# A change to a kernel

A Trainium2 kernel in raw Bass. Each change is traced through the code before it is run; then its result is given, and at the end why.

## The inputs

From the reference program:

~~~python
D_MODEL = 1024
BATCH = 1
SEQ = 1024
DEPTH = 1
CHUNK = 64
CONV_CH = D_MODEL // 2
CONV_WIDTH = 31
RET_HEADS = 8
RET_DV = (D_MODEL // 2) // RET_HEADS
RET_DK = RET_DV // 2
D_MIX = CONV_CH + RET_HEADS * RET_DV
N_MEM = 256
XATTN_HEADS = 4
XATTN_HEAD_DIM = D_MODEL // XATTN_HEADS
D_FF = 4 * D_MODEL
ROPE_BASE = 10000.0
EPS = 1e-6
IN_SPLITS = (CONV_CH, CONV_CH, RET_HEADS * RET_DK, RET_HEADS * RET_DK, RET_HEADS * RET_DV, RET_HEADS * RET_DV)
D_IN = sum(IN_SPLITS)
GRID_W = 64
CTX_LEN = 256
N_HEADS = 8
N_KV_HEADS = 2
HEAD_DIM = 64
GQA_GROUP = N_HEADS // N_KV_HEADS
ATT_WIDTH = N_HEADS * HEAD_DIM
KV_WIDTH = N_KV_HEADS * HEAD_DIM
CONV_WIDTH_2 = D_MODEL - ATT_WIDTH
CONV_GROUPS = 8
CONV_K = 3
WINDOW = 128
BLOCK = 128
ROPE_THETA = 10000.0
N_EXPERTS = 16
EC_CAPACITY_FACTOR = 2
D_EXPERT = 1024
IN_WIDTH = ATT_WIDTH + 2 * KV_WIDTH + 3 * CONV_WIDTH_2
_drawn_inputs = setup_inputs
def setup_inputs(seed=0):
    out = dict(first_inputs(seed))
    for name, value in second_inputs(seed + 1).items():
        if name != "x":
            out[name + "_2"] = value
    return out
def setup_inputs(seed=0):
    import zlib
    import numpy as np
    out = dict(_drawn_inputs(seed))
    spreads = {}
    factors = {'norm_mix_w': 2.868,
     'conv_b': 3.204,
     'conv_ln_w': 5.297,
     'conv_ln_b': 6.616,
     'ret_gn_w': 6.232,
     'norm_xattn_w': 8.0,
     'norm_mem_w': 8.0,
     'norm_mlp_w': 3.073,
     'ctx_2': 3.867,
     'b_ada_2': 4.615,
     'sink_2': 8.0,
     'g_ffn_2': 3.066}
    for name, (base, spread) in spreads.items():
        noise = np.random.default_rng([zlib.crc32(name.encode()), seed]).standard_normal(out[name].shape)
        drawn = base * np.exp(spread * noise) if base else spread * noise
        out[name] = __import__('jax').numpy.asarray(drawn.astype(out[name].dtype))
    for name, factor in factors.items():
        out[name] = (out[name] * factor).astype(out[name].dtype)
    return out
~~~

## The kernel

This version passes the check below. Parts that the changes do not touch are left out, as marked.

~~~python
from contextlib import ExitStack
import numpy as np
import concourse.bass as bass
from concourse import mybir
from concourse.alu_op_type import AluOpType as ALU
ACT = mybir.ActivationFunctionType
F32 = mybir.dt.float32
F32R = mybir.dt.float32r
BF16 = mybir.dt.bfloat16
I32 = mybir.dt.int32
U32 = mybir.dt.uint32
AX = mybir.AxisListType.X
P = 128
S = 1024
D = 1024
NT = S // P
# ... lines 17 to 28 left out
AH_, AD = 8, 64
CTX = 256
# ... lines 31 to 48 left out
def shape_constants():
# ... lines 50 to 56 left out
    tok = np.arange(S)
# ... lines 58 to 67 left out
    for h in range(HR):
        m = g[h] ** np.abs(i[:, None] - i[None, :]) * ((i[:, None] // 64) <= (i[None, :] // 64))
        r[:, RM + h * P:RM + (h + 1) * P] = m * scale
        rows = slice(32 * (h % 4), 32 * (h % 4) + 32)
# ... lines 72 to 77 left out
def build(nc, x, mem, positions, norm_mix_w, w_in, conv_w, conv_b, conv_ln_w, conv_ln_b, ret_gn_w, w_out,
# ... lines 79 to 82 left out
    xsave_d = nc.dram_tensor("x_between_blocks", (S, D), F32, kind="Internal").ap()
    h2_d = nc.dram_tensor("expert_tokens", (S, D), F32, kind="Internal").ap()
    acc_d = nc.dram_tensor("expert_sums", (S, D), F32, kind="Internal").ap()
    BASE = 16512
    K = 1024
    O_RAW, O_WH, O_WL = BASE, BASE + 16 * K, BASE + 32 * K
    O_AH, O_AL = BASE + 48 * K, BASE + 80 * K
    O_R = BASE + 112 * K
    O_S = O_R + 80 * K + 512
    O_T = O_S + 7 * K + 256
    def at(name, shape, dt, off):
        return nc.alloc_sbuf_tensor_at(name, shape, dt, offset=off)
# ... lines 95 to 97 left out
    AH = at("act_hi", [P, 8, S], F32R, O_AH)
    AL = at("act_lo", [P, 8, S], F32R, O_AL)
# ... lines 100 to 108 left out
    VT = at("vectors_T", [P, 4, 37], F32, o); o += 608
# ... lines 110 to 122 left out
    U = at("conv_in", [P, 4, S + PADT], F32, O_R)
    YC = at("conv_out", [P, 4, S], F32, O_R + 16 * K + 512)
    QK = at("ret_qk", [P, NT, 512], F32, O_R + 32 * K + 512)
    V = at("ret_v", [P, NT, 512], F32, O_R + 48 * K + 512)
    G = at("ret_gate", [P, NT, 512], F32, O_R + 64 * K + 512)
    SQ = at("conv_squares", [P, 4, S], F32, O_R)
    CH = at("conv_hi", [P, 4, S], F32R, O_R + 16 * K + 512)
    CL = at("conv_lo", [P, 4, S], F32R, O_R)
# ... lines 131 to 139 left out
    STATE = at("ret_state", [P, 2, 256], F32, o_state)
    RGQ = at("ret_columns", [P, 6], F32, o_state + 2048)
    VS = at("ret_v_mean", [P, 2, 8], F32, o_state + 2048 + 64)
# ... lines 143 to 149 left out
    SDL = at("conv_ln_rstd", [P, S], F32, o); o += 4096
# ... lines 151 to 154 left out
    QBD = at("ret_q_heads", [P, 2, 4, P], F32, o); o += 4096
    QX = at("ret_q_decayed", [P, 2, 2, P], F32, o); o += 2048
    KZ = at("ret_k_decayed", [P, 2, 256], F32, o); o += 2048
    ST = at("ret_scores", [P, 8, P], F32, o); o += 4096
    TKV = at("ret_kv", [P, 2, 256], F32, o); o += 2048
    assert o <= O_AL + 16 * K
    MTH = at("mem_hi", [P, 8, MEM], F32R, O_R + 16 * K)
    MTL = at("mem_lo", [P, 8, MEM], F32R, O_R + 24 * K)
    MX = at("mem_rows", [P, 2, D], F32, O_T)
    CTH = at("ctx_hi", [P, 8, CTX], F32R, O_R)
    CTL = at("ctx_lo", [P, 8, CTX], F32R, O_R + 8 * K)
    CX = at("ctx_rows", [P, 2, D], F32, O_R + 16 * K + 512)
    CSQ = at("ctx_squares", [P, D], F32, O_R)
    CSC = at("ctx_scale_row", [P, D], F32, O_R + 8 * K)
    QT = at("x_q_T", [P, 8, S], F32, O_R)
    XM = at("x_max", [P, 16, 2], F32, O_R + 32 * K)
    XL = at("x_sum", [P, 16, 2], F32, O_R + 32 * K + 128)
    KX = at("x_k_T", [P, 8, MEM], F32, O_R + 32 * K + 512)
    VX = at("x_v", [P, 2, D], F32, O_R + 40 * K + 512)
    PX = at("x_probs", [P, 2, 512], F32, O_T)
    PT = at("x_probs_T", [P, 2, 4, P], F32, O_T + 4 * K)
    UH = at("hidden_hi", [P, 4, S], F32R, O_R)
    UL = at("hidden_lo", [P, 4, S], F32R, O_R + 16 * K)
    UF = at("hidden_f32", [P, 2, 512], F32, O_T)
    ADR = at("ada_w", [P, 2, 2, 512], F32, O_R + 32 * K + 512)
    ADS = at("ada_sums", [P, 2, 2, 512], F32, O_R + 40 * K + 512)
    MODB = at("mod_out", [66, 2, 512], F32, O_T + 4 * K)
    GF = at("gain_row_final", [P, D], F32, O_T + 4 * K)
    JUNK = at("squares_row", [P, D], F32, O_T)
    GC = at("ctx_gain_row", [P, D], F32, O_R + 24 * K + 512)
    SHC = at("ctx_shift_row", [P, D], F32, O_R + 28 * K + 512)
    QR = at("rotated", [P, 2, 512], F32, O_T)
    RT2 = at("rotary_tmp", [P, 4, 256], F32, O_T + 4 * K)
# ... lines 188 to 194 stand in the diff
    U2 = at("short_conv_in", [P, 4, S + 2], F32, O_R)
    C2 = at("short_conv_out", [P, 4, S], F32, O_R + 16 * K + 512)
    o = O_R + 73 * K + 512
    RLX = at("w_inverse_sums", [P, 4, 2, AD], F32, o); o += 2048
    M2 = at("w_max", [P, 64], F32, o); o += 256
    NM2 = at("w_minus_max", [P, 64], F32, o); o += 256
    L2 = at("w_sum", [P, 64], F32, o); o += 256
    ES2 = at("w_sink_exp", [P, 64], F32, o); o += 256
    RLT = at("w_inverse_sums_T", [P, 512], F32, o); o += 2048
    assert o <= O_S
    P2 = at("w_probs", [P, 2, 640], F32, O_T)
    OTN = at("w_out_T", [P, 512], F32, O_T + 5 * K)
    PT4 = at("w_probs_T", [P, 2, 5, 4, P], F32, O_R + 8 * K)
    GT1 = at("gate_row1", [P, D], F32, O_R)
    SCT = at("scale_row", [P, D], F32, O_R + 4 * K)
    T1 = at("gated", [P, 2, 512], F32, O_T)
    HTR = at("router_in_T", [P, 2, 8, P], F32, O_R + 8 * K)
    o = O_R + 20 * K
    WR = at("router_w", [P, 8, NE], F32, o); o += 512
    RST = at("router_stats", [P, 4, 8], F32, o); o += 128
    REX = at("router_exp", [P, 2, NE], F32, o); o += 128
    SOT = at("slot_of_token", [P, NT, NE], F32, o); o += 512
    RSEL = at("token_and_gate", [P, NT, NE, 5], BF16, o); o += 1280
    IOTA = at("slot_numbers", [P, CAP], F32, o); o += 512
    GGS = at("chosen", [P, NE, 5], F32, o); o += 320
    TIDF = at("chosen_token", [P, NE], F32, o); o += 64
    GVT = at("chosen_gate", [P, NE], F32, o); o += 64
    assert o <= O_R + 23 * K + 512
# ... lines 223 to 252 left out
    with ExitStack() as stack:
        def sem(name):
            return stack.enter_context(nc.semaphore(name))
# ... lines 256 to 258 left out
        nm_sd, nm_xn, nm_tp, nm_hi, nm_lo = (sem(s) for s in ("nm_sd", "nm_xn", "nm_tp", "nm_hi", "nm_lo"))
# ... lines 260 to 275 left out
        CONV_ORDER = [(0, "b", 0), (0, "a", 0), (1, "b", 0), (1, "a", 0), (0, "b", 1), (0, "a", 1), (1, "b", 1), (1, "a", 1),
                      (2, "b", 0), (2, "a", 0), (2, "b", 1), (2, "a", 1), (3, "b", 0), (3, "a", 0), (3, "b", 1), (3, "a", 1)]
        T_C = [plan(1, "a" if part == "b" else "d") for _, part, _ in CONV_ORDER][0]
        T_QK, T_V, T_G = plan(8, "d"), plan(8, "a"), plan(8, "a")
# ... lines 280 to 336 left out
        def split_hi(b, off=0, width=512, js=range(4)):
            for j in js:
# ... lines 339 to 345 left out
                nc.scalar.activation(WH[:, 2 * j:2 * j + 2, 0:width], raw[:, half, 2 * (j % 2):2 * (j % 2) + 2, 0:width],
                                     ACT.Copy).then_inc(w_hi, 1)
# ... lines 348 to 359 left out
        def tok(t):
            return slice(t * P, (t + 1) * P)
# ... lines 362 to 381 left out
        def gemm_features(b, n0, before=None, after=None, off=0):
# ... lines 383 to 399 left out
        def gemm_pair(b, n0, col, begins, ends, after=None):
# ... lines 401 to 421 left out
        def norm_rows(i, src, shift=None, gain=GAIN, dst=None):
            nc.vector.wait_ge(nm_sd, i + 1)
            dlink(nc.vector.reciprocal(RS[:, i:i + 1], SD[:, i:i + 1]))
            xn = XN[:, i % 2, :] if dst is None else dst
# ... lines 426 to 430 left out
            r.then_inc(nm_xn, 1)
        def norm_transpose(i, banks=4, free=None, src=None):
            nc.tensor.wait_ge(nm_xn, i + 1)
# ... lines 434 to 441 left out
        def norm_hi(i, dst):
            for hb in range(2):
                q = 2 * i + hb
                nc.scalar.wait_ge(nm_tp, q + 1)
                nc.scalar.activation(dst[:, 4 * hb:4 * hb + 4, :], BK[4 + q % 4][:, :].rearrange("p (c n) -> p c n", c=4),
                                     ACT.Copy).then_inc(nm_hi, 1)
        def norm_lo(i, hi, dst):
            for hb in range(2):
                q = 2 * i + hb
                nc.vector.wait_ge(nm_hi, q + 1)
                nc.vector.tensor_tensor(dst[:, 4 * hb:4 * hb + 4, :],
                                        BK[4 + q % 4][:, :].rearrange("p (c n) -> p c n", c=4),
                                        hi[:, 4 * hb:4 * hb + 4, :], ALU.subtract).then_inc(nm_lo, 1)
        def query_rows(t):
            return QRT[:, (t + 4) % NT, :].rearrange("p (h f) -> p h f", f=AD)
        def query_parts(t, kv):
            hi, lo = (slice(0, AD), slice(AD, P)) if kv == 0 else (slice(AD, P), slice(0, AD))
            return QST[:, t % 2, 4 * kv:4 * kv + 4, hi], QST[:, t % 2, 4 * kv:4 * kv + 4, lo]
# ... lines 460 to 516 left out
            gemm_tokens(b + 1, n0 + 8, after=lambda t: norm_transpose(ni + t - 1) if t >= 1 else None)
        N_MIX, N_XAT, N_MEM, N_MLP = 0, 8, 16, 18
        N_B2, N_CTX, N_EXP = 26, 34, 36
        ADA_COLS = 6 * D // 512
        ADA_BOTH = 2
        ada_in = [sem("ada_in0"), sem("ada_in1")]
        bias_in, mod_made, mod_out = sem("bias_in"), sem("mod_made"), [sem("mod_out0"), sem("mod_out1")]
        ada_n, ada_free, ada_acc = sem("ada_products"), sem("ada_piece_used"), sem("ada_acc")
        c_tp, c_silu = sem("c_transposed"), sem("c_silu_then_masks")
        vt_sb = sem("vectors_then_ones_ready")
        pad_done = sem("pad_done")
        trig = sem("trig_then_token_gates_ready")
        conv_n = sem("conv_ops_then_one_hot")
        ret_tp, ret_qx, ret_k, ret_kz = sem("ret_qk_T"), sem("ret_q_decayed"), sem("ret_k_copied"), sem("ret_kz")
        ret_s, ret_st, ret_y, ret_kv, ret_state = (sem(s) for s in ("ret_s", "ret_masked", "ret_y_sum", "ret_kv_sum", "ret_state_new"))
        ret_yg, ret_sq, ret_var, ret_sd, ret_yn, ret_ty, ret_hi, ret_lo = (
            sem(s) for s in ("ret_y_gated", "ret_sq", "ret_var", "ret_sd", "ret_yn", "ret_ty", "ret_hi", "ret_lo"))
        ret_gg, ret_in = sem("ret_gate_gained"), sem("ret_consts_in")
        ln_mean, ln_d, ln_sq, ln_var, ln_sd, ln_rstd, ln_yn, ln_silu, ln_hi, ln_lo = (
            sem("ln_" + s) for s in ("mean", "d", "sq", "var", "sd", "rstd", "yn", "silu", "hi", "lo"))
        x2_in = [sem(f"x_again{t}") for t in range(NT)]
        rows_in = sem("mem_and_ctx_rows_in")
        xa_s, xa_m, xa_e, xa_p, xa_t, xa_pt, xa_o, xa_hi, xa_lo = (
            sem("xa_" + s) for s in ("scores", "max_then_query_lo", "exp_then_query_hi", "probs", "probs_T_then_query_T",
                                     "copied_then_query_copied", "out", "hi", "lo"))
        qs_lo, qs_hi, qs_tp, qs_cp, QS0 = xa_m, xa_e, xa_t, xa_pt, 16
        u_sq, u_hi, u_lo = sem("hidden_squared"), sem("hidden_hi_made"), sem("hidden_lo_made")
        mod_in, gain_made = sem("mod_rows_in"), sem("gain_made")
# ... lines 545 to 551 stand in the diff
        at_sx, at_es, at_rl, at_rt, at_rb, at_on, at_hi, at_lo = (
            sem("wa_" + s) for s in ("sink_sum", "sink_exp", "inverse", "inverse_T", "inverse_copied", "normed", "hi", "lo"))
        h2_out, x3_out = [sem("h2_out0"), sem("h2_out1")], sem("x3_out")
        x3_new, rt_r, rt_m, rt_e, rt_a, rt_at = (
            sem("router_" + s) for s in ("x", "sum", "max", "exp", "aff", "aff_T"))
        tk, tk_tp, tk_out = sem("smallest_chosen"), sem("smallest_chosen_T"), sem("chosen_out")
        sel_c, sel_r, sel_m, sel_p, oh_made, oh_done = vt_sb, trig, c_silu, kz_zero, conv_n, c2_n
        ew_in, ew_half = x_in[:6], [sem(f"expert_w_half{i}") for i in range(3)]
        xs_in, y_out, y_free = sem("expert_rows_in"), sem("expert_out_stored"), sem("expert_out_free")
        ex_xl = sem("ex_rows_lo")
        W_SPLIT = 4 * (B_W2 + 2)
        POOL_LO = 3
        ex_xt, ex_xc, ex_g, ex_sg, ex_u, ex_he, ex_ht, ex_hc, ex_d, ex_y, ex_gv = (
            sem("ex_" + s) for s in ("rows_T", "rows_copied", "gate", "silu", "up", "hidden", "hidden_T", "hidden_copied",
                                     "down", "out", "gate_col"))
        fin_out = sem("final_out")
        BULK = [x_in[6], x_in[7], x_in[0], x_in[1], x_in[2], x_in[2], x_in[3], x_in[3]]
        BULK_COUNT = [32, 32, 288, 288, 304, 304, 304, 304]
        block = stack.enter_context(nc.Block())
        @block.sync
        def _(sp):
            sp.dma_start(GAIN[:, :], norm_mix_w.partition_broadcast(P)).then_inc(cst_in, 16)
            for t in range(NT):
                sp.dma_start(X[:, t, :], x[0, tok(t), :]).then_inc(x_in[t], 16)
                if t == 0:
                    sp.dma_start(CST[:, :], consts).then_inc(cst_in, 16)
                if t == 3:
                    for half in range(2):
# ... lines 580 to 646 left out
        def _(pool):
            def row(dst, src, s):
                nc.gpsimd.dma_start(dst, src.partition_broadcast(dst.shape[0])).then_inc(s, 16)
# ... lines 650 to 673 left out
            def ln_scale(h):
                pool.wait_ge(ln_rstd, h + 1)
                for c in range(4):
                    y = YC[:, c, 512 * h:512 * (h + 1)]
                    i_ = pool.tensor_tensor(y, y, SDL[:, 512 * h:512 * (h + 1)], ALU.mult)
                i_.then_inc(ln_yn, 1)
# ... lines 680 to 704 left out
            pool.wait_ge(nm_xn, N_MEM)
# ... lines 706 to 715 left out
            def ada_loads(f, first=False):
                for i in range(8):
                    if not first:
                        pool.wait_ge(ada_free, 8 * (f - 1) + (i - 1))
                    elif i >= 2:
                        pool.wait_ge(ada_free, i - 1)
                    k = 2 * (i % 4)
                    pool.dma_start(ADR[:, i % 2, :, :], w_ada_2[0, P * k:P * (k + 2), bass.ds(1024 * (f - 1) + 512 * (i // 4), 512)]
                                   .rearrange("(k p) n -> p k n", p=P)).then_inc(ada_in[i % 2], 16)
                    if i == 1 and not first:
                        mod_store(f - 1, 1)
                mod_store(f, 0)
            ada_loads(1, first=True)
            with pool.Fori(2, NFB - 1) as f:
                ada_loads(f)
            mod_store(NFB - 2, 1)
            for n in range(2):
                pool.wait_ge(mod_out[n], 16 * (ADA_COLS // 2))
            row(GAIN[:, :], g_mix_2[0], mod_in)
            row(XN[:, 0, :], mod_d[0, D:2 * D], mod_in)
            row(SHIFT[:, :], mod_d[0, 0:D], mod_in)
            row(GF[:, :], norm_f_w, mod_in)
            pool.wait_ge(acc_ready, T_ML + 24 * NFB)
            pool.dma_start(CX[:, 0, :], ctx_2[0, tok(0), :]).then_inc(rows_in, 16)
            pool.dma_start(CX[:, 1, :], ctx_2[0, tok(1), :]).then_inc(rows_in, 16)
            row(GC[:, :], g_mix_2[0], rows_in)
            row(CSC[:, :], mod_d[1, D:2 * D], rows_in)
            row(SHC[:, :], mod_d[1, 0:D], rows_in)
# ... lines 744 to 749 stand in the diff
            pool.memset(AFFALL[:, :, :], -1.0).then_inc(u2_pad, 1)
            pool.wait_ge(qs_tp, QS0 + 2 * NT)
            row(GT1[:, :], mod_d[0, 2 * D:3 * D], mod_in)
            row(SCT[:, :], mod_d[0, 4 * D:5 * D], mod_in)
            pool.wait_ge(at_lo, 8)
            for t in range(NT):
                pool.memset(RSEL[:, t, :, 0], float(P * t)).then_inc(u2_pad, 1)
            row(GAIN[:, :], g_ffn_2[0], mod_in)
            row(SHIFT[:, :], mod_d[0, 3 * D:4 * D], mod_in)
            for t in range(NT):
                pool.dma_start(X[:, t, :], xsave_d[tok(t), :]).then_inc(x2_in[t], 16)
            pool.dma_start(WR[:, :, :], w_router_2[0].rearrange("(k p) n -> p k n", p=P)).then_inc(wr_in, 16)
            for t in range(NT):
                pool.wait_ge(x3_new, t + 1)
                pool.dma_start(acc_d[tok(t), :], X[:, t, :]).then_inc(x3_out, 16)
                pool.wait_ge(nm_xn, N_EXP + t + 1)
                pool.dma_start(h2_d[tok(t), :], XN[:, t % 2, :]).then_inc(h2_out[t % 2], 16)
            row(GT2[:, :], mod_d[0, 5 * D:6 * D], gt2_in)
            pool.wait_ge(x3_out, 16 * NT)
            pool.wait_ge(rt_a, NT)
            aff = AFFALL[:, :, 0:NE]
            pool.tensor_copy(RSEL[:, :, :, 2], aff).then_inc(sel_r, 1)
            pool.wait_ge(sel_r, 3)
            pool.tensor_tensor(GRST[:, :, :], aff, RSEL[:, :, :, 2], ALU.subtract).then_inc(sel_r, 1)
            pool.wait_ge(sel_r, 4)
            pool.tensor_copy(RSEL[:, :, :, 3], GRST[:, :, :]).then_inc(sel_r, 1)
            pool.wait_ge(sel_r, 5)
            pool.tensor_tensor(RSEL[:, :, :, 4], GRST[:, :, :], RSEL[:, :, :, 3], ALU.subtract).then_inc(sel_r, 1)
            for n in range(POOL_LO):
                slot, c = n // 2, slice(2 * (n % 2), 2 * (n % 2) + 2)
# ... lines 780 to 809 left out
        def _(act):
# ... lines 811 to 822 left out
            def sigmoid_half(i):
                c, part, h = CONV_ORDER[i]
                if part == "b":
# ... lines 826 to 838 left out
            for t in range(NT):
# ... lines 840 to 842 left out
                for h in range(HR):
                    c = slice(DV * h, DV * (h + 1))
                    i_ = act.activation(V[:, t, c], acc(T_V + t)[:, c], ACT.Copy, accum_out=VS[:, 0, h:h + 1])
                alink(i_)
                alink(act.activation(VS[:, 1, :], VS[:, 0, :], ACT.Copy, scale=-1.0 / DV))
                for h in range(HR):
                    c = slice(DV * h, DV * (h + 1))
                    i_ = act.activation(V[:, t, c], acc(T_V + t)[:, c], ACT.Identity, bias=VS[:, 1, h:h + 1])
                i_.then_inc(acc_act, 1)
# ... lines 852 to 854 left out
            def ret_copy(t):
# ... lines 856 to 860 left out
                act.activation(QKT[:, :, :], BK[4][:, :].rearrange("p (g n) -> p g n", g=4), ACT.Copy)
                for g in range(2):
                    for r in range(4):
                        i_ = act.activation(QBD[:, g, r, :], BK[4][:, g * P:(g + 1) * P], ACT.Copy, scale=RGQ[:, 2 + r:3 + r])
                i_.then_inc(ret_k, 1)
            def ret_hi_copy(t):
                act.wait_ge(ret_ty, t + 1)
                act.activation(AH[:, 4:8, tok(t)], back_bank(t)[:, :].rearrange("p (c n) -> p c n", c=4), ACT.Copy).then_inc(ret_hi, 1)
# ... lines 869 to 876 left out
            def ln_out(h):
                act.wait_ge(ln_yn, h + 1)
                for c in range(4):
                    i_ = act.activation(SQ[:, c, 512 * h:512 * (h + 1)], YC[:, c, 512 * h:512 * (h + 1)], ACT.Silu,
                                        scale=VT[:, c, 32:33], bias=VT[:, c, 33:34])
                i_.then_inc(ln_silu, 1)
                act.wait_ge(ln_silu, h + 1)
                act.activation(half(CH, h), half(SQ, h), ACT.Copy).then_inc(ln_hi, 1)
# ... lines 885 to 909 left out
            def query_copy(qb, m, n):
                h, c = m // 4, m % 4
                act.wait_ge(acc_ready, n + 1)
                act.activation(QT[:, 4 * qb + c, h * 512:(h + 1) * 512], acc(n), ACT.Copy).then_inc(acc_act, 1)
# ... lines 914 to 919 left out
            for kb in range(2):
                for c in range(4):
# ... lines 922 to 925 left out
                    act.activation(KX[:, 4 * kb + c, :], acc(n)[:, 0:MEM], ACT.Copy).then_inc(acc_act, 1)
            for vb in range(2):
                for m in range(2):
# ... lines 929 to 932 left out
                    act.activation(VX[:, m, 512 * vb:512 * (vb + 1)], acc(n), ACT.Copy).then_inc(acc_act, 1)
# ... lines 934 to 937 left out
            for u in range(16 + 2):
                if u < 16:
# ... lines 940 to 942 left out
                    for h in range(2):
                        i_ = act.activation(PX[:, u % 2, 256 * h:256 * (h + 1)], BK[4 + u % 2][:, 256 * h:256 * (h + 1)], ACT.Exp,
                                            bias=XM[:, u, h:h + 1], scale=XD ** -0.5, accum_out=XL[:, u, h:h + 1])
                    i_.then_inc(xa_e, 1)
                if 1 <= u <= 16:
# ... lines 948 to 951 left out
                    act.activation(PT[:, w % 2, :, :], BK[6 + w % 2].rearrange("p (c n) -> p c n", c=4), ACT.Copy).then_inc(xa_pt, 1)
                if u >= 2:
# ... lines 954 to 956 left out
                    act.activation(AH[:, 4 * hp:4 * hp + 4, tok(t)], BK[w % 4].rearrange("p (c n) -> p c n", c=4),
                                   ACT.Copy).then_inc(xa_hi, 1)
            residual_act(B_XO, T_XO, N_MLP)
            def hidden_hi(m, f):
                h, c = m // 4, m % 4
                act.wait_ge(u_sq, f * 8 + m + 1)
                act.activation(UH[:, c, h * 512:(h + 1) * 512], UF[:, m % 2, :], ACT.Copy).then_inc(u_hi, 1)
# ... lines 964 to 973 left out
            def mod_copy(f, i, first=False):
# ... lines 975 to 977 left out
                rows = slice(64 * i, 64 * i + 2)
                act.activation(MODB[rows, i, :], BK[6 + i][rows, :], ACT.Copy).then_inc(mod_made, 1)
# ... lines 980 to 983 left out
                split_hi(B_ML + 2, off=2 * f)
            mlp_block(0)
            split_hi(B_ML + 2)
            with_ada(1, first=True)
            with act.Fori(2, NFB - 1) as f:
                with_ada(f)
            mlp_block(NFB - 1)
            act.wait_ge(gain_made, 1)
            for t in range(NT + 2):
                if t < NT:
                    act.wait_ge(acc_dve, freed(T_ML + 24 * (NFB - 1) + 8 + 2 * t + 1)[1])
                    plain_stats(t, X[:, t, :])
                if 1 <= t <= NT:
                    act.wait_ge(pl_x, t)
                    norm_stats(N_B2 + t - 1, X[:, t - 1, :])
                if t == NT - 2:
                    split_hi(B_I2)
                if t == NT + 1:
                    act.wait_ge(rows_in, 32 + 16 * 5)
                    for m in range(2):
                        norm_stats(N_CTX + m, CX[:, m, :], junk=CSQ[:, :])
                if t >= 2:
                    norm_hi(N_B2 + t - 2, a_hi(t - 2))
            def key_copy(j):
                act.wait_ge(rt_tp, j + 1)
                if j == 0:
                    act.wait_ge(x_saved, 16 * NT)
                    act.wait_ge(nm_xn, N_CTX)
# ... lines 1012 to 1018 stand in the diff
            for j in range(8):
                key_copy(j)
            for m in range(8):
                if m == 0:
                    act.wait_ge(u2_pad, 1)
                if m == 3:
                    split_hi(B_I2 + 2)
                c, h = pair_part(m)
                act.wait_ge(acc_ready, T_CG + m + 1)
                act.activation(U2[:, c, 1 + h * 512:1 + (h + 1) * 512], acc(T_CG + m), ACT.Copy).then_inc(acc_act, 1)
                if m < 2:
                    key_copy(8 + m)
            def query_hi(t):
                act.wait_ge(acc_dve, freed(T_Q2 + t)[1])
                if t >= 2:
                    act.wait_ge(qs_tp, QS0 + 2 * (t - 1))
                for kv in range(2):
                    i_ = act.activation(query_parts(t, kv)[0], query_rows(t)[:, 4 * kv:4 * kv + 4, :], ACT.Copy)
                i_.then_inc(qs_hi, 1)
            def query_copy2(t, kv, bank):
                act.wait_ge(qs_tp, QS0 + 2 * t + kv + 1)
                act.activation((AL if kv else AH)[:, 0:4, tok(t)], BK[bank].rearrange("p (c n) -> p c n", c=4),
                               ACT.Copy).then_inc(qs_cp, 1)
            def conv_hi(h):
                act.wait_ge(acc_dve, freed(T_BG + 5 + 2 * h)[1])
                act.activation(AH[:, 4:8, 512 * h:512 * (h + 1)], C2[:, :, 512 * h:512 * (h + 1)], ACT.Copy).then_inc(c2_hi, 1)
            split_hi(B_I2 + 3)
            act.wait_ge(c2_n, 12)
# ... lines 1047 to 1050 left out
            for t in range(2):
                for kv in range(2):
                    query_copy2(t, kv, 4 + 2 * t + kv)
# ... lines 1054 to 1056 left out
            for v in range(64 + 15):
# ... lines 1058 to 1066 left out
                if 2 <= v <= 65 and v % 2 == 0:
                    probs_copy(v - 2, lambda dst, src: act.activation(dst, src, ACT.Copy), act, at_ca)
                if 1 <= v <= 64:
# ... lines 1070 to 1075 left out
                    act.activation(P2[:, x % 2, 0:w], PAIR[x % 2][:, 0:w], ACT.Exp, bias=NM2[:, x:x + 1], scale=AD ** -0.5,
# ... lines 1077 to 1080 left out
                if v >= 11 and (v - 11) % 8 == 0 and v < 64 + 11:
# ... lines 1082 to 1085 left out
                    act.activation(RLT[:, :], BK[6 + (t + 1) % 2][:, :], ACT.Copy).then_inc(at_rb, 1)
                if v >= 15 and (v - 15) % 8 == 0 and v < 64 + 15:
                    t = (v - 15) // 8
                    act.wait_ge(at_on, t + 1)
                    act.activation(AH[:, 0:4, tok(t)], OTN[:, :].rearrange("p (c n) -> p c n", c=4), ACT.Copy).then_inc(at_hi, 1)
# ... lines 1091 to 1095 left out
            def h2_copy(t):
                for hb in range(2):
# ... lines 1098 to 1101 left out
                    act.activation(HTR[:, t % 2, 4 * hb:4 * hb + 4, :], BK[4 + q % 2].rearrange("p (c n) -> p c n", c=4),
                                   ACT.Copy).then_inc(nm_hi, 1)
# ... lines 1104 to 1115 left out
            def expert_w_hi(slot, e):
                act.wait_ge(ew_in[slot], 16 * e + 32)
                for j in range(2):
                    act.activation(EWH[slot][:, 2 * j:2 * j + 2, :], EW[slot][:, 2 * j:2 * j + 2, :], ACT.Copy).then_inc(w_hi, 1)
            def expert_rows_hi(e):
                act.wait_ge(ex_xt, e + 1)
                act.activation(XTH[:, :, :], PAIR[3][:, :].rearrange("p (c n) -> p c n", c=8), ACT.Copy).then_inc(ex_xc, 1)
# ... lines 1123 to 1130 left out
            def expert_act(e, more=True, first=False):
# ... lines 1132 to 1142 left out
                act.activation(HTE[:, :, :], PAIR[3][:, :].rearrange("p (c n) -> p c n", c=8), ACT.Copy).then_inc(ex_hc, 1)
# ... lines 1144 to 1153 left out
        def _(dve):
# ... lines 1155 to 1194 left out
            def gated_half(i):
                c, part, h = CONV_ORDER[i]
                if part == "a":
# ... lines 1198 to 1204 left out
            def conv_tap(c, halves):
                j = taps_done[c][halves[0]]
                lo, n = 512 * halves[0], 512 * len(halves)
                src, dst = U[:, c, j + lo:j + lo + n], YC[:, c, lo:lo + n]
                w = VT[:, c, j:j + 1]
                if j == 0:
                    i1 = max(i for i, (cc, part, h) in enumerate(CONV_ORDER) if cc == c and part == "a" and h in halves)
                    dve.wait_ge(acc_dve, freed(T_C + i1)[1])
                    i_ = dve.tensor_scalar(dst, src, w, VT[:, c, 31:32], ALU.mult, ALU.add)
                else:
                    dve.wait_ge(conv_n, max(last_tap[c][h] for h in halves))
                    i_ = dve.scalar_tensor_tensor(out=dst, in0=src, scalar=w, in1=dst, op0=ALU.mult, op1=ALU.add)
                i_.then_inc(conv_n, 1)
# ... lines 1218 to 1222 left out
            def conv_taps(n, channels):
                for _ in range(n):
                    left = [c for c in channels if taps_done[c][0] < TAPS]
                    conv_tap(min(left, key=lambda c_: (c_ == taps_n[1], taps_done[c_][0])), (0, 1))
# ... lines 1227 to 1230 left out
            def rope(t):
                dve.wait_ge(acc_ready, T_QK + t + 1)
                ps = acc(T_QK + t)[:, :].rearrange("p (h a f) -> p h a f", a=2, f=16)
# ... lines 1234 to 1238 left out
                dve.tensor_tensor(tmp[0], ps[:, :, 0, :], co, ALU.mult)
                dve.tensor_tensor(tmp[1], ps[:, :, 1, :], si, ALU.mult)
                dve.tensor_tensor(tmp[2], ps[:, :, 0, :], si, ALU.mult)
                dlink(dve.tensor_tensor(tmp[3], ps[:, :, 1, :], co, ALU.mult))
# ... lines 1243 to 1279 left out
            def ret_mask(t):
# ... lines 1281 to 1283 left out
                for g in range(2):
                    i_ = dve.tensor_tensor(ST[:, 4 * g:4 * g + 4, :], BK[5 + g][:, :].rearrange("p (h n) -> p h n", h=4),
                                           RMK[:, 512 * g:512 * (g + 1)].rearrange("p (h n) -> p h n", h=4), ALU.mult)
                i_.then_inc(ret_st, 1)
            def ret_state_new(t):
# ... lines 1289 to 1293 left out
                for g in range(2):
                    i_ = dve.scalar_tensor_tensor(out=STATE[:, g, :], in0=STATE[:, g, :], scalar=RGQ[:, g:g + 1],
                                                  in1=TKV[:, g, :], op0=ALU.mult, op1=ALU.add)
                i_.then_inc(ret_state, 1)
# ... lines 1298 to 1353 left out
            for u in range(16 + 3):
                if u < 16:
                    dve.wait_ge(xa_s, u + 1)
                    ps = BK[4 + u % 2].rearrange("p (h n) -> p h n", h=2)
                    dlink(dve.tensor_reduce(XM[:, u, :], ps, AX, ALU.max))
# ... lines 1359 to 1365 left out
                if u < 16:
                    dve.wait_ge(xa_e, u + 1)
                    dlink(dve.reciprocal(XL[:, u, :], XL[:, u, :]))
                    for h in range(2):
                        pr = PX[:, u % 2, 256 * h:256 * (h + 1)]
                        i_ = dve.tensor_scalar(pr, pr, XL[:, u, h:h + 1], None, ALU.mult)
                    i_.then_inc(xa_p, 1)
# ... lines 1373 to 1444 left out
            def rotate(src, dst, heads, t):
# ... lines 1446 to 1452 left out
                dve.tensor_tensor(dst[:, :, 0, :], tmp[0], tmp[1], ALU.subtract)
                return dve.tensor_tensor(dst[:, :, 1, :], tmp[2], tmp[3], ALU.add)
# ... lines 1455 to 1463 left out
            def rotate_key(j):
                n = T_KV + j
                dve.wait_ge(acc_ready, n + 1)
                if j >= 2:
                    dve.wait_ge(rt_tp, j - 1)
                else:
                    dve.wait_ge(x_saved, 16 * NT)
# ... lines 1471 to 1480 left out
                dlink(dve.tensor_copy(hi, rows.unsqueeze(2).to_broadcast([P, 2, 2, AD])))
                dve.tensor_tensor(KS[:, j % 2, 2 * P:3 * P].rearrange("p (v f) -> p v f", v=2), rows, hi[:, :, 0, :],
                                  ALU.subtract).then_inc(acc_dve, 1)
            def query_lo(t):
                dve.wait_ge(qs_hi, QS0 + t + 1)
                for kv in range(2):
                    hi, lo = query_parts(t, kv)
                    i_ = dve.tensor_tensor(lo, query_rows(t)[:, 4 * kv:4 * kv + 4, :], hi, ALU.subtract)
                i_.then_inc(qs_lo, 1)
# ... lines 1490 to 1496 left out
            for m in range(2):
                norm_rows(N_CTX + m, CX[:, m, :], shift=SHC, gain=GC, dst=CX[:, m, :])
            rotate_query(2)
            rotate_query(3)
            norm_lo(N_CTX, CTH[:, :, tok(0)], CTL[:, :, tok(0)])
            rotate_query(4)
            rotate_query(5)
            norm_lo(N_CTX + 1, CTH[:, :, tok(1)], CTL[:, :, tok(1)])
# ... lines 1505 to 1510 left out
            def short_conv(pair):
                for j in range(3):
                    for c in (2 * pair, 2 * pair + 1):
                        if j == 0:
                            i_ = dve.tensor_scalar(C2[:, c, :], U2[:, c, 0:S], VT[:, c, 34:35], None, ALU.mult)
                        else:
                            dve.wait_ge(c2_n, 6 * pair + 2 * (j - 1) + c % 2 + 1)
                            i_ = dve.scalar_tensor_tensor(out=C2[:, c, :], in0=U2[:, c, j:j + S], scalar=VT[:, c, 34 + j:35 + j],
                                                          in1=C2[:, c, :], op0=ALU.mult, op1=ALU.add)
                        i_.then_inc(c2_n, 1)
# ... lines 1521 to 1531 left out
            def conv_lo(h):
                dve.wait_ge(c2_hi, h + 1)
                cols = slice(512 * h, 512 * (h + 1))
# ... lines 1535 to 1547 left out
            for v in range(64 + 16):
# ... lines 1549 to 1556 left out
                if v < 64:
# ... lines 1558 to 1561 left out
                    dve.tensor_scalar(NM2[:, v:v + 1], M2[:, v:v + 1], -AD ** -0.5, NSINK[:, h:h + 1], ALU.mult,
# ... lines 1563 to 1566 left out
                if v >= 9 and (v - 9) % 8 == 0 and v < 64 + 9:
# ... lines 1568 to 1574 left out
                    dve.tensor_copy(RLX[:, :, :, :], ls.rearrange("p (c a) -> p c a", a=2).unsqueeze(3).to_broadcast([P, 4, 2, AD])
# ... lines 1576 to 1600 left out
            for half in range(2):
# ... lines 1602 to 1606 left out
                for t in range(NT + (4 if half else 0)):
                    if t < NT:
# ... lines 1609 to 1617 left out
                        i_ = dve.tensor_tensor(xs, xs, tmp, ALU.add)
                        if half == 1:
                            i_.then_inc(x3_new, 1)
                        else:
                            dlink(i_)
                    if half == 1:
                        if t < NT:
                            norm_rows(N_EXP + t, X[:, t, :], shift=SHIFT)
                        if 2 <= t < NT + 2:
                            router_max(t - 2)
                            router_norm(t - 2)
            dve.wait_ge(rt_at, 1)
            for r in range(CAP // 8):
                v8 = SRT[:, 8 * r:8 * r + 8]
                lst = LST[:, :] if r else BK[4][:, 0:2 * P]
                dlink(dve.max(out=v8, in_=lst))
                if r < CAP // 8 - 1:
                    dlink(dve.match_replace(out=LST[:, :], in_to_replace=v8, in_values=lst, imm_value=-1.0))
            dve.tensor_copy(MRG[0:32, :], SRT[64:96, ::-1])
            dlink(dve.tensor_copy(MRG[32:64, :], SRT[96:128, ::-1]))
            dlink(dve.tensor_tensor(BIT[0:64, 0, :], SRT[0:64, :], MRG[0:64, :], ALU.max))
            for n, dist in enumerate((64, 32, 16, 8, 4, 2, 1)):
                a, b = (BIT[0:64, i, :].rearrange("p (b a d) -> p b a d", a=2, d=dist) for i in (n % 2, 1 - n % 2))
                dve.tensor_tensor(b[:, :, 0, :], a[:, :, 0, :], a[:, :, 1, :], ALU.max)
                dlink(dve.tensor_tensor(b[:, :, 1, :], a[:, :, 0, :], a[:, :, 1, :], ALU.min))
            dlink(dve.tensor_copy(MRG[0:32, :], BIT[32:64, 1, ::-1]))
            dlink(dve.tensor_tensor(BIT[0:32, 0, :], BIT[0:32, 1, :], MRG[0:32, :], ALU.max))
            dlink(dve.tensor_reduce(SRT[0:32, 0:1], BIT[0:32, 0, :], AX, ALU.min))
            dve.tensor_copy(MRG[0:32, :], SRT[0:32, 0:1].to_broadcast([32, CAP])).then_inc(tk, 1)
            dve.wait_ge(tk_tp, 1)
# ... lines 1648 to 1654 stand in the diff
            dve.wait_ge(x3_out, 16 * NT)
            def one_hot(e):
                if e >= 6:
                    dve.wait_ge(oh_done, 12 + e - 5)
                dve.tensor_tensor(OHB[:, e % 6, :, :], SOT[:, :, e].unsqueeze(2).to_broadcast([P, NT, CAP]),
                                  IOTA[:, :].unsqueeze(1).to_broadcast([P, NT, CAP]), ALU.is_equal).then_inc(oh_made, 1)
            def chosen(lo, hi, bank):
                dve.wait_ge(oh_done, 12 + hi)
                dlink(dve.tensor_copy(GGS[:, lo:hi, :], BK[bank][:, 5 * lo:5 * hi].rearrange("p (e n) -> p e n", n=5)))
                dlink(dve.tensor_tensor(TIDF[:, lo:hi], GGS[:, lo:hi, 0], GGS[:, lo:hi, 1], ALU.add))
                dve.tensor_copy(GI[:, lo:hi], TIDF[:, lo:hi]).then_inc(tk_out, 1)
                dlink(dve.tensor_tensor(GVT[:, lo:hi], GGS[:, lo:hi, 2], GGS[:, lo:hi, 3], ALU.add))
                dlink(dve.tensor_tensor(GV[:, lo:hi], GVT[:, lo:hi], GGS[:, lo:hi, 4], ALU.add))
            one_hot(0)
            chosen(0, 1, 4)
            for e in range(1, 4):
                one_hot(e)
            chosen(1, 4, 5)
            def first_w_lo(lo, hi):
                for n in range(lo, hi):
                    slot, c = n // 2, slice(2 * (n % 2), 2 * (n % 2) + 2)
                    dve.wait_ge(w_hi, W_SPLIT + n + 1)
                    dve.tensor_tensor(EWL[slot][:, c, :], EW[slot][:, c, :], EWH[slot][:, c, :], ALU.subtract).then_inc(w_ready, 1)
            dve.wait_ge(w_ready, W_SPLIT + POOL_LO)
            first_w_lo(POOL_LO, 5)
            def expert_hidden(e, first=False):
                dve.wait_ge(ex_sg, e + 1)
                dve.wait_ge(ex_u, e + 1)
# ... lines 1683 to 1693 left out
            def expert_w_lo(slot, e):
                for j in range(2):
                    c = slice(2 * j, 2 * j + 2)
# ... lines 1697 to 1735 left out
            for half in range(2):
                cols = slice(512 * half, 512 * (half + 1))
# ... lines 1738 to 1743 left out
        def _(pe):
# ... lines 1745 to 1752 left out
            for i, (c, part, h) in enumerate(CONV_ORDER):
# ... lines 1754 to 1763 left out
                col = (256 if part == "b" else 0) + P * (c % 2)
# ... lines 1765 to 1974 left out
            def key_transpose(j):
                pe.wait_ge(acc_dve, freed(T_KV + j)[1])
                if j < 4:
                    pe.wait_ge(nm_lo, 2 * N_CTX + j + 1)
                else:
                    pe.wait_ge(rt_cp, j - 3)
                for c in range(3):
                    m = pe.transpose(BK[4 + j % 4][:, c * P:(c + 1) * P], QR[:, j % 2, c * P:(c + 1) * P], IDN)
                m.then_inc(rt_tp, 1)
            def beside_queries(t):
                if 1 <= t < 4:
                    norm_transpose(N_B2 + NT - 4 + t)
                if 5 <= t < 7:
                    norm_transpose(N_CTX + t - 5, src=CX[:, t - 5, :])
            gemm_tokens(B_I2, T_Q2, before=lambda t: pe.wait_ge(nm_lo, 2 * (N_B2 + t + 1)), after=beside_queries)
            def kv_lhs(i):
                return (CTH[:, :, tok(i - NT)], CTL[:, :, tok(i - NT)]) if i >= NT else (AH[:, :, tok(i)], AL[:, :, tok(i)])
            def before_keys(i):
                if i >= NT:
                    pe.wait_ge(nm_lo, 2 * (N_CTX + i - NT + 1))
            def beside_keys(i):
                if i >= 2:
                    key_transpose(i - 2)
            gemm_tokens(B_I2 + 1, T_KV, hi=10, lhs=kv_lhs, rhs_cols=(0, 256), before=before_keys, after=beside_keys, ends=False)
            gemm_pair(B_I2 + 1, T_CG, 256, False, True, after=lambda m: key_transpose(8 + m) if m < 2 else None)
            gemm_pair(B_I2 + 2, T_CG + 4, 0, True, False)
            gemm_pair(B_I2 + 2, T_HV, 256, False, True)
            gemm_pair(B_I2 + 3, T_HV + 4, 0, True, False)
            gemm_pair(B_I2 + 3, T_BG, 256, False, True)
            def query_transpose(t, kv, bank):
                pe.wait_ge(qs_lo, QS0 + t + 1)
                for n in range(4):
                    m = pe.transpose(BK[bank][:, n * P:(n + 1) * P], QSF[:, t % 2, 4 * kv + n, :], IDN)
                m.then_inc(qs_tp, 1)
            def first_queries2(m):
                if m == 1:
                    pe.wait_ge(rt_cp, 10)
                    for t in range(2):
                        for kv in range(2):
                            query_transpose(t, kv, 4 + 2 * t + kv)
# ... lines 2015 to 2020 stand in the diff
                    if t >= 1:
                        pe.wait_ge(at_on, t)
                    if kv == 1:
                        pe.wait_ge(qs_cp, QS0 + 2 * (t + 2) + 1)
                    query_transpose(t + 2, kv, 6 + (t + 1) % 2)
                if 2 <= v <= 65:
                    y = v - 2
                    pe.wait_ge(at_e, y + 1)
                    if y >= 1 and y % 2 == 0:
                        pe.wait_ge(at_c, y // 2)
                    elif y >= 1:
                        pe.wait_ge(at_ca, (y + 1) // 2)
                    for n in range(5 if 0 < y // 8 < 7 else 4):
                        m = pe.transpose(PAIR[2][:, n * P:(n + 1) * P], P2[:, y % 2, n * P:(n + 1) * P], IDN)
                    m.then_inc(at_t, 1)
                if v < 64:
                    t, h = v // 8, v % 8
                    if v >= 2:
                        pe.wait_ge(at_e, v - 1)
                    if t >= 2 and h == 0:
                        pe.wait_ge(qs_cp, QS0 + 2 * t + 2)
# ... lines 2042 to 2048 stand in the diff
                        spans.append((512, CTX + P * near[2], P))
# ... lines 2050 to 2056 stand in the diff
                                          stop=True, skip_group_check=True)
                    m.then_inc(at_s, 1)
                if v >= 10 and (v - 10) % 8 == 0 and v < 64 + 10:
                    t = (v - 10) // 8
                    pe.wait_ge(at_rl, t + 1)
                    if t >= 1:
                        pe.wait_ge(at_on, t)
                    if t + 2 < NT:
                        pe.wait_ge(qs_cp, QS0 + 2 * t + 6)
                    for n in range(4):
                        m = pe.transpose(BK[6 + (t + 1) % 2][:, n * P:(n + 1) * P], RLX[:, n, :, :].rearrange("p a f -> p (a f)"), IDN)
                    m.then_inc(at_rt, 1)
                if 6 <= v <= 69:
                    g, part = (v - 6) // 4, (v - 6) % 4
                    t, kv = g // 2, g % 2
                    if part == 0:
                        pe.wait_ge(at_c, 2 * g + 2)
                        pe.wait_ge(at_ca, 2 * g + 2)
                        if kv == 0 and t >= 1:
                            pe.wait_ge(at_rb, t)
                        if kv == 0 and t >= 2:
                            pe.wait_ge(at_on, t - 1)
                    keys = [0, 1] + [2 + kt for kt in local_tiles(t)]
                    more = len(keys) - 4
                    for n in range(part + more * (part > 0), part + more + 1):
                        for par in range(2):
                            m = pe.matmul(BK[6 + t % 2][64 * par:64 * par + 64, 256 * kv:256 * kv + 256],
                                          V2[:, keys[n], 64 * kv:64 * kv + 64], PT4[:, g % 2, n, par:4:2, :], start=(n == 0),
                                          stop=(n == len(keys) - 1), skip_group_check=True)
                    if part == 3:
# ... lines 2087 to 2127 left out
            m.then_inc(sel_p, 1)
# ... lines 2129 to 2152 left out
            def split_product(pair, slot, e, full, half_done):
                for k in range(8):
# ... lines 2155 to 2157 left out
                    for half in range(2):
                        c = slice(512 * half, 512 * (half + 1))
# ... lines 2160 to 2215 left out
def kernel(**inputs):
# ... lines 2217 to 2224 left out
    out = nc.dram_tensor("out_0", (1, S, D), F32, kind="ExternalOutput").ap()
    build(nc, **args, out=out)
    return run_bass_kernel_spmd(nc, [arrays], core_ids=[0]).results[0]["out_0"]
~~~

## The check

Each version is built for the chip and then run in the instruction-level simulator with its race detector on. The run must end, and the outputs must be finite and agree with the reference within bounds. A version can fail by a data race, a semaphore race, a deadlock, NaN or inf, wrong values, a read of memory that it has not written, or a refusal by the build. The simulator fills memory that was never written with NaN and refuses most reads of bytes that still belong to an earlier tile.

## Change 1, to the kernel above

~~~diff
--- before.py
+++ after.py
@@ -188,7 +188,8 @@
     KS = at("w_k_parts", [P, 2, 512], F32R, O_T)
     QRT = at("w_q_rows", [P, NT, 512], F32, O_R + 32 * K + 512)
     KHH = at("w_k_hi_T", [P, 2, CTX + S], F32R, O_R + 48 * K + 512)
-    KLO = at("w_k_lo_T", [P, CTX + S], F32R, O_R + 58 * K + 512)
+    KLO = at("w_k_lo_T", [P, 2, CTX + S], F32R, O_R + 58 * K + 512)
+    KLZ = at("w_k_lo_T_f32", [P, 2, CTX + S], F32, O_R + 58 * K + 512)
     QST = at("w_q_parts", [P, 2, 8, P], F32R, O_R)
     QSF = at("w_q_parts_f32", [P, 2, 8, P], F32, O_R)
     V2 = at("w_v", [P, 10, P], F32, O_R + 68 * K + 512)
@@ -545,7 +546,7 @@
         wr_in, gt2_in = sem("router_w_in"), sem("gate_row2_in")
         pl_sq, pl_sd, pl_x = sem("final_sum"), sem("final_rms"), sem("final_rows")
         x_saved = sem("x_saved")
-        rt_tp, rt_cp, kz_zero = sem("rot_transposed"), sem("rot_copied"), sem("slots_counted")
+        rt_tp, rt_cp, kz_zero = sem("rot_transposed"), sem("rot_copied"), sem("k_zeroed_then_slots")
         u2_pad, c2_n, c2_hi, c2_lo = sem("short_conv_pad_then_token_tiles"), sem("short_conv_ops_then_chosen"), sem("short_conv_hi"), sem("short_conv_lo")
         at_s, at_m, at_e, at_t, at_c, at_ca, at_o = (
             sem("wa_" + s) for s in ("scores", "max", "exp", "probs_T", "copied_dve", "copied_act", "out_T"))
@@ -744,6 +745,11 @@
             for t in range(NT):
                 pool.wait_ge(pl_x, t + 1)
                 pool.dma_start(xsave_d[tok(t), :], X[:, t, :]).then_inc(x_saved, 16)
+            pool.wait_ge(x_saved, 16 * NT)
+            pool.wait_ge(nm_xn, N_CTX)
+            pool.memset(KLZ[64:128, 0, :], 0.0).then_inc(kz_zero, 1)
+            pool.memset(KLZ[0:64, 1, :], 0.0).then_inc(kz_zero, 1)
+            pool.wait_ge(kz_zero, 2)
             pool.wait_ge(acc_ready, T_KV + 10)
             pool.memset(U2[:, :, 0:S + 2:S + 1], 0.0).then_inc(u2_pad, 1)
             pool.wait_ge(c2_lo, 2)
@@ -1012,7 +1018,8 @@
                 ps = BK[4 + j % 4]
                 i_ = tok(key_slot(j))
                 act.activation(KHH[:, :, i_], ps[:, 0:2 * P].rearrange("p (v n) -> p v n", v=2), ACT.Copy)
-                act.activation(KLO[:, i_], ps[:, 2 * P:3 * P], ACT.Copy).then_inc(rt_cp, 1)
+                act.activation(KLO[0:64, 0, i_], ps[0:64, 2 * P:3 * P], ACT.Copy)
+                act.activation(KLO[64:128, 1, i_], ps[64:128, 2 * P:3 * P], ACT.Copy).then_inc(rt_cp, 1)
             norm_hi(N_CTX, CTH[:, :, tok(0)])
             norm_hi(N_CTX + 1, CTH[:, :, tok(1)])
             split_hi(B_I2 + 1)
@@ -1648,7 +1655,7 @@
             least = BK[5][:, 0:NE].unsqueeze(1).to_broadcast([P, NT, NE])
             dve.tensor_tensor(MSK[:, 0, :, :], AFFALL[:, :, 0:NE], least, ALU.is_gt)
             dve.tensor_tensor(MSK[:, 1, :, :], AFFALL[:, :, 0:NE], least, ALU.is_equal).then_inc(sel_m, 1)
-            dve.wait_ge(sel_p, 1)
+            dve.wait_ge(sel_p, 3)
             dlink(dve.tensor_tensor(SOP[:, :, :, :], BK[5][:, 256:512].rearrange("p (a t e) -> p a t e", a=2, e=NE), MSK[:, :, :, :],
                                     ALU.mult))
             dlink(dve.tensor_tensor(SOT[:, :, :], SOP[:, 0, :, :], SOP[:, 1, :, :], ALU.add))
@@ -2015,6 +2022,7 @@
             gemm_pair(B_I2 + 4, T_BG + 4, 0, True, True, after=first_queries2)
             pe.wait_ge(acc_dve, freed(T_BG + 7)[1])
             pe.wait_ge(qs_cp, QS0 + 4)
+            pe.wait_ge(kz_zero, 2)
             for v in range(64 + 11):
                 if v % 8 in (7, 1) and 7 <= v < 50:
                     t, kv = (v - 7) // 8, (v - 7) % 8 // 2
@@ -2042,7 +2050,6 @@
                     ps = PAIR[v % 2]
                     kv = h // 4
                     q = (AL if kv else AH)[:, h % 4, tok(t)]
-                    part = slice(AD * kv, AD * (kv + 1))
                     near = local_tiles(t)
                     spans = [(0, 0, CTX), (CTX, CTX + P * near[0], 2 * P)]
                     if len(near) == 3:
@@ -2050,7 +2057,7 @@
                     for dst, key, n in spans:
                         beside = [i for i, kt in enumerate(near) if kt != t and dst <= CTX + P * i < dst + n]
                         pe.matmul(ps[:, dst:dst + n], q, KHH[:, kv, key:key + n], start=True, stop=False, skip_group_check=True)
-                        m = pe.matmul(ps[:, dst:dst + n], q[part, :], KLO[part, key:key + n], start=False, stop=not beside,
+                        m = pe.matmul(ps[:, dst:dst + n], q, KLO[:, kv, key:key + n], start=False, stop=not beside,
                                       skip_group_check=True)
                         for i in beside:
                             m = pe.matmul(ps[:, CTX + P * i:CTX + P * (i + 1)], IDB[:, :], MKB[:, int(near[i] > t), :], start=False,
~~~

### Trace

1. The hunks in order.
 - Allocation: `KLO` grows from `[P, 1280]` to `[P, 2, 1280]`, still at `O_R + 58 * K + 512`; a new F32 alias `KLZ` covers the same bytes.
 - Semaphores: only the string name of `kz_zero` changes. It remains the object that `sel_p` aliases.
 - Pool: waits on `x_saved` and `nm_xn`, two memsets of half-partition blocks of `KLZ`, increments and a wait on `kz_zero`.
 - ACT `key_copy`: one 128-partition copy becomes two 64-partition copies.
 - DVE: `sel_p` threshold 1 becomes 3.
 - PE: a new `kz_zero` wait before the attention loop; `part` goes away.
 - PE: the low-part matmul uses all 128 partitions of `q` and `KLO[:, kv, ...]`.

2. Space. `KLO` now takes 2 × 1280 × 4 = 10240 bytes, exactly 10 KiB, so it ends at `O_R + 68 * K + 512`. `V2` starts there and is 10 × 128 × 4 = 5120 bytes, ending at 73 KiB + 512, where `RLX` starts. `KHH` is 10 KiB from 48 KiB + 512 and ends at the start of `KLO`. No overlap among these.

3. What used the added 5 KiB (63.5 to 68.5 KiB past `O_R`) before? `ret_v` and `ret_gate` lie there in the retention phase. The allocation of `X` is left out. However, `key_copy(0)` waits `x_saved, 16 * NT` and `nm_xn, N_CTX` before writing `KHH`, which points to X rows in this region. Is a memset possible over live X rows? Pool issues eight saves, each adding 16, then waits 16 × 8 = 128, the full total, so every save has finished reading. `nm_xn` ≥ 34 means `norm_rows` 0 to 33 are done, and 26 to 33 are the block's eight rows. Each `norm_rows` first waits `nm_sd`, so the ACT statistics on that row precede it. The memsets are behind both readers.

4. The region's next owner. X is reloaded from `xsave_d` by Pool DMAs after `pool.wait_ge(at_lo, 8)`, which closes the last attention tile, hence all its score products. The memsets themselves are complete before this because Pool waits `kz_zero, 2` straight after them. The Trainium skill's GPSIMD page says consecutive Pool instructions do not bar the Q7 cores from one another; that explicit completion wait covers the point.

5. Do the memsets collide with ACT's key copies? Pool writes partitions 64 to 127 of plane 0 and 0 to 63 of plane 1. ACT writes `KLO[0:64, 0, i_]` and `KLO[64:128, 1, i_]`. The bytes are disjoint, so no order between them is needed. For j = 0, 5 and 9 each copy fills one 128-column slot; ten slots make 1280 columns. Together the four blocks cover every partition and column of both planes, so nothing unwritten is read.

6. Are the writes visible to PE? The copies' `then_inc(rt_cp, 1)` sits on the last of three ACT instructions; ACT is strict FIFO, as the Trainium skill's TensorE page states. PE waits `rt_cp, 10` in `first_queries2` at m = 1, before the attention loop. For the zeros, PE waits `kz_zero, 2` just before `for v in range(64 + 11)`. Both kinds of writer are covered before v = 0 and so for v = 63.

7. Is the arithmetic unchanged? `query_parts` for kv = 0 puts the query high part in 0:64 and the low part in 64:128; kv = 1 swaps them. The old product took `q[part]` with `part` equal to the high half. Now for kv = 0, plane 0 has key low parts at 0:64 and zeros at 64:128; query low times zero vanishes. For kv = 1, plane 1 has zeros at 0:64 and key low at 64:128, where the query high part is. `rotate_key` writes the low parts in `KS[:, j % 2, 256:384]` as (v f), so the transpose leaves kv 0 in rows 0:64 and kv 1 in rows 64:128, as ACT picks them. Query parts are finite, so zero products add no NaN.

8. PSUM flags: the first matmul keeps `start=True` and the low one `start=False, stop=not beside`, on the same `ps[:, dst:dst + n]`. With 128-row operands the group keeps its bank and columns; n is at most 256. No other removed line uses `part` in this block: the later `part` in the PE loop is assigned from `(v - 6) % 4`.

9. `kz_zero` counting. Pool adds 2. PE adds 1 through `m.then_inc(sel_p, 1)`, in a later place on the same queue as its own wait for 2. The DVE wait for 3 is therefore met only by all three. Could PE's increment meet Pool's or PE's wait for 2? It cannot be issued until 2 has been reached by Pool's pair. Threshold 1 would have been met early by a memset; the changed constant prevents that. Other lines using `sel_p` may be among those left out.

10. Deadlock. Pool's new waits need its own saves and DVE's norm rows 26 to 33. Those rows need gain, scale and shift loads issued earlier by Pool, plus `pl_x`. Nothing they need is visible after the new waits. ACT's `u2_pad, 1` at m = 0 then depends on Pool passing `acc_ready, T_KV + 10`, as before, with the new memsets first. PE waits for `kz_zero` after the block's input projections, while Pool waits only for earlier ones. No cycle appears.

11. Legality. Pool memset in SBUF is allowed, with starts 0 and 64. ACT reads PSUM and writes SBUF at matching start partitions. The 4-byte offsets are aligned. The memset uses an F32 name while PE reads F32R at the same bytes; zero is exact in either, and the other half is written by ACT under F32R. The Trainium skill does not say how a builder treats that alias.

12. Weighing. The riskiest new access is Pool's zeroing of the added 5 KiB beside live X rows; `x_saved, 16 * NT` with `nm_xn, N_CTX` closes it, and `pe.wait_ge(kz_zero, 2)` closes the reading side. The alias and unseen uses of `sel_p` leave a small remainder. The forecast is a pass.

Verdict before the run: it passes the check (chance of passing: 90 in 100).

### Result

The version read memory that it had not written, or went out of bounds.

~~~text
RuntimeError: Attempt to read data for sbuf tensor w_k_lo_T_133 (id: 90) accessed memory that's potentially conflicting with
  - w_k_lo_T_f32_134 (line 94, 
~~~

## Trying a fix

The message refuses a read of `w_k_lo_T_133` (id 90), which is `KLO`, over bytes conflicting with `w_k_lo_T_f32_134`, which is `KLZ`; line 94 is the allocation in `at`, and the text is cut there. Change 1 lets Pool zero half of each plane through `KLZ`, while `key_copy` fills the other half through `KLO`. The widened matmul then reads all 128 partitions of `KLO[:, kv, key:key + n]`, so one read meets bytes of two tensors. The alias `QSF` passes, read by `pe.transpose` over blocks written through `QST`. The `KLZ` memsets set the fault off. A repair must write both halves under `KLO`. `key_copy` can: its PSUM block is finite on all partitions, and `ACT.Copy` with scale 0.0 gives F32R zeros that `rt_cp` already covers. No other printed read mixes names this way.

~~~diff
--- before.py
+++ after.py
@@ -190,5 +190,4 @@
     KHH = at("w_k_hi_T", [P, 2, CTX + S], F32R, O_R + 48 * K + 512)
     KLO = at("w_k_lo_T", [P, 2, CTX + S], F32R, O_R + 58 * K + 512)
-    KLZ = at("w_k_lo_T_f32", [P, 2, CTX + S], F32, O_R + 58 * K + 512)
     QST = at("w_q_parts", [P, 2, 8, P], F32R, O_R)
     QSF = at("w_q_parts_f32", [P, 2, 8, P], F32, O_R)
@@ -547,5 +546,5 @@
         pl_sq, pl_sd, pl_x = sem("final_sum"), sem("final_rms"), sem("final_rows")
         x_saved = sem("x_saved")
-        rt_tp, rt_cp, kz_zero = sem("rot_transposed"), sem("rot_copied"), sem("k_zeroed_then_slots")
+        rt_tp, rt_cp, kz_zero = sem("rot_transposed"), sem("rot_copied"), sem("slots_counted")
         u2_pad, c2_n, c2_hi, c2_lo = sem("short_conv_pad_then_token_tiles"), sem("short_conv_ops_then_chosen"), sem("short_conv_hi"), sem("short_conv_lo")
         at_s, at_m, at_e, at_t, at_c, at_ca, at_o = (
@@ -746,9 +745,4 @@
                 pool.wait_ge(pl_x, t + 1)
                 pool.dma_start(xsave_d[tok(t), :], X[:, t, :]).then_inc(x_saved, 16)
-            pool.wait_ge(x_saved, 16 * NT)
-            pool.wait_ge(nm_xn, N_CTX)
-            pool.memset(KLZ[64:128, 0, :], 0.0).then_inc(kz_zero, 1)
-            pool.memset(KLZ[0:64, 1, :], 0.0).then_inc(kz_zero, 1)
-            pool.wait_ge(kz_zero, 2)
             pool.wait_ge(acc_ready, T_KV + 10)
             pool.memset(U2[:, :, 0:S + 2:S + 1], 0.0).then_inc(u2_pad, 1)
@@ -1019,4 +1013,6 @@
                 i_ = tok(key_slot(j))
                 act.activation(KHH[:, :, i_], ps[:, 0:2 * P].rearrange("p (v n) -> p v n", v=2), ACT.Copy)
+                act.activation(KLO[64:128, 0, i_], ps[64:128, 2 * P:3 * P], ACT.Copy, scale=0.0)
+                act.activation(KLO[0:64, 1, i_], ps[0:64, 2 * P:3 * P], ACT.Copy, scale=0.0)
                 act.activation(KLO[0:64, 0, i_], ps[0:64, 2 * P:3 * P], ACT.Copy)
                 act.activation(KLO[64:128, 1, i_], ps[64:128, 2 * P:3 * P], ACT.Copy).then_inc(rt_cp, 1)
@@ -1656,5 +1652,5 @@
             dve.tensor_tensor(MSK[:, 0, :, :], AFFALL[:, :, 0:NE], least, ALU.is_gt)
             dve.tensor_tensor(MSK[:, 1, :, :], AFFALL[:, :, 0:NE], least, ALU.is_equal).then_inc(sel_m, 1)
-            dve.wait_ge(sel_p, 3)
+            dve.wait_ge(sel_p, 1)
             dlink(dve.tensor_tensor(SOP[:, :, :, :], BK[5][:, 256:512].rearrange("p (a t e) -> p a t e", a=2, e=NE), MSK[:, :, :, :],
                                     ALU.mult))
@@ -2023,5 +2019,4 @@
             pe.wait_ge(acc_dve, freed(T_BG + 7)[1])
             pe.wait_ge(qs_cp, QS0 + 4)
-            pe.wait_ge(kz_zero, 2)
             for v in range(64 + 11):
                 if v % 8 in (7, 1) and 7 <= v < 50:
~~~

All four blocks of each key slot now carry one tensor name, and the ten slots fill all 1280 columns of both planes. The zeros precede the copy that increments `rt_cp`, which PE awaits at 10, and follow the waits on `x_saved` and `nm_xn` in `key_copy(0)`. With Pool's two increments gone, `sel_p` counts from zero again and its wait returns to 1. What remains is a fault the refused read hid, or trouble with a zero scale. Chance of passing: 88 in 100.

The patched version passed the check.

The run confirms that `KLO` written through one name by ACT passes. It tests neither the zero-scale copies nor the removed waits alone; the version was not run on a chip. Nor does it show that a repair "must write both halves under `KLO`": this is one way that passed, and it removes the name `KLZ` altogether. By the code the patch only quiets the check: the same zeros reach the same bytes, in order either way. It gives up Pool's memsets and their `kz_zero` handshake for twenty more ACT copies. That ten slots fill 1280 columns rests on the left-out `key_slot`.

## Why change 1 failed

The deciding rule comes from the check's text: most reads of bytes that still belong to an earlier tile are refused. The message names `KLZ` as the tensor in conflict with the read of `KLO`. Why the read of `KLO` trips it, while the read of `QSF` over bytes written through `QST` does not, is not shown. Before the change `KLO` had one name, one printed writer, ACT, and no zero half. A chip has addresses only, and the waits order the writes before the reads, so by the code only the checker objects; not run on a chip.

The trace in hindsight. Step 11 held the fault: "The memset uses an F32 name while PE reads F32R at the same bytes". It judged the dtype and the value zero, then left the name question open. Step 5 concluded "nothing unwritten is read" from four blocks covering every byte, which holds by address but leaves out the names. Step 6 likewise settled order only. Step 12 put the alias down to "a small remainder", and its forecast of a pass was wrong: the deciding new access was not Pool's zeroing beside the X rows, which it called the riskiest, but the widened read of `KLO`.

Setting the writers beside the reader by name, as the printed check asks, would have shown the mixture. The `QST`/`QSF` pair made the outcome less than certain, but called for a comparison that no step made. The space sums of step 2, the arithmetic of step 7 and the `kz_zero` count of step 9 hold.

To carry over. When a change fills part of a buffer through a second tensor name over the same bytes, list for each read which name wrote every part of it; a read through one name over bytes last written through the other can be refused even when fully ordered.
